# A change to a kernel

A Trainium2 kernel in Tile for eight cores. Each change is traced through the code before it is run; then its result is given, and at the end why.

## The inputs

From the reference program:

~~~python
D_MODEL = 1024
BATCH = 1
SEQ = 1024
DEPTH = 1
N_META = 16
SSM_WIDTH = 1024
SSM_GROUP = 16
SSM_GROUPS = SSM_WIDTH // SSM_GROUP
SSM_STATE = 64
DT_MIN = 1e-3
DT_MAX = 1e-1
HGRN_WIDTH = 1024
HGRN_HEAD_DIM = 128
HGRN_HEADS = HGRN_WIDTH // HGRN_HEAD_DIM
HGRN_CHUNK = 16
D_FF = 2816
CONV_WIDTH = 3
EPS = 1e-6
IN_COLS = SSM_WIDTH + 4 * HGRN_WIDTH + 2 * D_MODEL
kernel_name = 'hybrid_s5_hgrn2_gated_merge_block'
_drawn_inputs = setup_float32
def setup_float32(seed: int = 0) -> dict:
    key = jax.random.key(0)
    ks = jax.random.split(key, 24)
    f32 = jnp.float32
    def nrm(k, shape, scale):
        return jax.random.normal(k, shape, f32) * scale
    n_idx = jnp.arange(SSM_STATE, dtype=f32)
    return {
        'x': nrm(ks[0], (BATCH, SEQ, D_MODEL), 1.0),
        'meta_tokens': nrm(ks[1], (N_META, D_MODEL), 1.0),
        'mix_norm_g': 1.0 + nrm(ks[2], (DEPTH, D_MODEL), 0.02),
        'w_in': nrm(ks[3], (DEPTH, D_MODEL, IN_COLS), D_MODEL ** -0.5),
        'ssm_lambda_re': -0.5 + nrm(ks[4], (DEPTH, SSM_GROUPS, SSM_STATE), 0.01),
        'ssm_lambda_im': math.pi * n_idx + nrm(ks[5], (DEPTH, SSM_GROUPS, SSM_STATE), 0.01),
        'ssm_log_dt': jax.random.uniform(ks[6], (DEPTH, SSM_GROUPS), f32, math.log(DT_MIN), math.log(DT_MAX)),
        'ssm_b_re': nrm(ks[7], (DEPTH, SSM_GROUPS, SSM_STATE, SSM_GROUP), (2 * SSM_GROUP) ** -0.5),
        'ssm_b_im': nrm(ks[8], (DEPTH, SSM_GROUPS, SSM_STATE, SSM_GROUP), (2 * SSM_GROUP) ** -0.5),
        'ssm_c_re': nrm(ks[9], (DEPTH, SSM_GROUPS, SSM_GROUP, SSM_STATE), SSM_STATE ** -0.5),
        'ssm_c_im': nrm(ks[10], (DEPTH, SSM_GROUPS, SSM_GROUP, SSM_STATE), SSM_STATE ** -0.5),
        'ssm_d': nrm(ks[11], (DEPTH, SSM_WIDTH), 1.0),
        'ssm_w_glu': nrm(ks[12], (DEPTH, SSM_WIDTH, SSM_WIDTH), SSM_WIDTH ** -0.5),
        'w_ssm_proj': nrm(ks[13], (DEPTH, SSM_WIDTH, D_MODEL), SSM_WIDTH ** -0.5),
        'hgrn_lb_logits': nrm(ks[14], (DEPTH + 1, HGRN_WIDTH), 0.1),
        'hgrn_norm_g': 1.0 + nrm(ks[15], (DEPTH, HGRN_HEAD_DIM), 0.02),
        'w_hgrn_proj': nrm(ks[16], (DEPTH, HGRN_WIDTH, D_MODEL), HGRN_WIDTH ** -0.5),
        'w_out': nrm(ks[17], (DEPTH, D_MODEL, D_MODEL), D_MODEL ** -0.5),
        'ffn_norm_g': 1.0 + nrm(ks[18], (DEPTH, D_MODEL), 0.02),
        'w_up': nrm(ks[19], (DEPTH, D_MODEL, 2 * D_FF), D_MODEL ** -0.5),
        'conv_w': nrm(ks[20], (DEPTH, CONV_WIDTH, 2 * D_FF), CONV_WIDTH ** -0.5),
        'conv_b': nrm(ks[21], (DEPTH, 2 * D_FF), 0.01),
        'w_down': nrm(ks[22], (DEPTH, D_FF, D_MODEL), D_FF ** -0.5),
        'final_norm_g': 1.0 + nrm(ks[23], (D_MODEL,), 0.02),
    }
def setup_float32(seed=0):
    import zlib
    import numpy as np
    out = dict(_drawn_inputs(seed))
    spreads = {}
    factors = {'mix_norm_g': 3.572,
     'ssm_lambda_re': 64.0,
     'ssm_lambda_im': 25.256,
     'ssm_log_dt': 25.84,
     'ssm_b_re': 36.152,
     'ssm_b_im': 35.768,
     'ssm_c_re': 35.968,
     'ssm_c_im': 35.872,
     'hgrn_norm_g': 8.0,
     'ffn_norm_g': 12.265,
     'conv_b': 23.195,
     'final_norm_g': 8.447}
    for name, (base, spread) in spreads.items():
        noise = np.random.default_rng([zlib.crc32(name.encode()), seed]).standard_normal(out[name].shape)
        drawn = base * np.exp(spread * noise) if base else spread * noise
        out[name] = __import__('jax').numpy.asarray(drawn.astype(out[name].dtype))
    for name, factor in factors.items():
        out[name] = (out[name] * factor).astype(out[name].dtype)
    return out
def setup_inputs():
    return {k: jnp.asarray(v).astype(jnp.bfloat16) for k, v in setup_float32(0).items()}
~~~

## The kernel

This version passes the check below. Parts that the changes do not touch are left out, as marked.

~~~python
import math
import ml_dtypes
import numpy as np
import concourse.bass as bass
from concourse import mybir
from concourse.kernels.custom_comms import mesh
from concourse.kernels.custom_comms.operand import get_peer_info
from concourse.libnrt import PhysicalAddress
from concourse.replica_groups import logical_to_physical_core_id
AF = mybir.ActivationFunctionType
ALU = mybir.AluOpType
F32 = mybir.dt.float32
BF = mybir.dt.bfloat16
MULT, ADD, SUB = ALU.mult, ALU.add, ALU.subtract
CORES = ("core_a", "core_b", "hbm")
NT = 1040
EPS = 1e-6
MAGIC = 12582912.0
TWO_PI = 2.0 * math.pi
GROUPS = [list(range(8))]
CH = [(0, 272), (272, 656), (656, 1040)]
PIECES = [(0, 256), (256, 512), (512, 1024)]
TRIPLES = [(0, 3), (3, 6), (6, 8)]
def input_shard_spec():
    return {
        "ssm_lambda_re": (None, CORES, None),
        "ssm_lambda_im": (None, CORES, None),
        "ssm_log_dt": (None, CORES),
        "ssm_b_re": (None, CORES, None, None),
        "ssm_b_im": (None, CORES, None, None),
        "ssm_c_re": (None, CORES, None, None),
        "ssm_c_im": (None, CORES, None, None),
        "ssm_d": (None, CORES),
        "hgrn_lb_logits": (None, CORES),
    }
def _constants():
    f = np.zeros((128, 144), np.float32)
    f[:, 0:9] = np.arange(9)
    f[:64, 9:13] = [0.25, 0.5, 0.25, 0.5]
    f[64:, 9:13] = [0.0, 0.25, 0.5, 0.75]
    f[:, 13:143] = np.arange(130)
    b = np.zeros((128, 416), np.float32)
    i = np.arange(128)
# ... lines 44 to 49 left out
class _InOrder:
    def __init__(self, tc, engine):
        self.tc, self.engine, self.on, self.last = tc, engine, False, None
    def __getattr__(self, name):
# ... lines 54 to 56 left out
        def run(*args, **kw):
            ins_ = call(*args, **kw)
            if hasattr(ins_, "ins"):
                if self.last is not None:
                    self.tc.add_manual_dep(
# ... lines 62 to 70 left out
def kernel(tc, ins, outs):
    nc = tc.nc
    S = nc.sync
    V, A, T, G = (_InOrder(tc, e) for e in (nc.vector, nc.scalar, nc.tensor, nc.gpsimd))
    def in_order(on, engines=(V, A, T, G)):
        for e in engines:
            e.on = on
# ... lines 78 to 85 left out
    def wload(dst, src):
        d = S.dma_start(out=dst, in_=src)
        if len(loads) >= ahead[0]:
            tc.add_manual_dep(
                d.ins,
                loads[-ahead[0]].ins.name,
                mybir.DependencyInfo(mybir.DependencyClass.Sync, mybir.DependencyReason.DATA),
                reason="limit loads in flight",
            )
        loads.append(d)
        return d
    keep = tc.alloc_tile_pool(name="keep", bufs=1)
    psum = tc.alloc_tile_pool(name="psum", bufs=3, space=bass.MemoryType.PSUM)
    psumf = tc.alloc_tile_pool(name="psumf", bufs=3, space=bass.MemoryType.PSUM)
    psumg = tc.alloc_tile_pool(name="psumg", bufs=2, space=bass.MemoryType.PSUM)
    arena = tc.alloc_tile_pool(name="arena", bufs=1)
    W_, X_, A_ = 0, 65536, 113152
    offs_ = {}
    def region(base, items):
        for name, size in items:
            offs_[name] = base
            base += (size + 31) // 32 * 32
        return base
    region(W_, [("wglu", 16384), ("wsp", 16384), ("whp", 16384), ("wout", 16384)])
    region(W_, [("every", 16384), ("dn1", 8192), ("dn2", 8192), ("dn3", 8192), ("dn0", 8192)])
    region(
        W_ + 49152,
# ... lines 113 to 116 left out
    region(
        W_ + 49152,
        [("hid", 5632), ("cv0", 1024), ("cv1", 1024), ("cv2", 1024), ("sl0", 512), ("sl1", 512), ("sl2", 512)]
        + [("ss", 32)],
    )
    region(X_, [("xT", 16640), ("xg", 16640)] + [(f"wA{i}", 2048) for i in range(7)])
# ... lines 123 to 126 left out
    e_ = region(offs_["wA0"], [("sendA", 2080), ("sendC", 4160)])
    region(e_, [("gB", 2048), ("ot", 2048), ("junk0", 1024), ("junk1", 1024), ("tg", 4096)])
    e_ = region(
        A_,
# ... lines 131 to 134 left out
    end_a = region(
        e_,
        [("rstd", 4160), ("gza", 2080), ("gzb", 2080), ("uT", 2112), ("Yg", 2080), ("oT", 4160), ("ogz", 2080), ("ogs", 2080)]
        + [("sendB", 2080), ("dg", 768), ("mk", 288), ("u9", 288), ("bR", 256), ("bI", 256), ("crow", 512), ("vrow", 256)]
        + [("lr", 32), ("li", 32), ("ld", 32), ("dsk", 256), ("dt8", 32), ("tau8", 64), ("cwr", 512), ("em", 160)]
        + [("rho", 128), ("rst", 64), ("msb", 64), ("jk", 256)]
        + [(f"{n}{h}", 768) for h in range(2) for n in ("ek", "eq", "kr")]
        + [(f"{n}{h}", 1536) for n in ("fs", "cu") for h in range(2)]
        + [("qz", 2080), ("kt", 2080), ("qt", 2080), ("kk_", 2304), ("vt", 2304), ("sc", 2304), ("ma", 2304), ("mb", 2304)],
    )
    for alias, name in (
        [("u130", "fs0"), ("rt", "ogz"), ("rt2", "gza"), ("os0", "ek0"), ("os1", "eq0")]
        + [("or0", "fs0"), ("or1", "fs1"), ("or2", "cu0"), ("sp2", "r4"), ("sp3", "w4"), ("ogz", "qz"), ("ogs", "kt")]
    ):
        offs_[alias] = offs_[name]
    offs_["m1"] = A_ + 57344
    region(X_, [("kvs", 8192), ("sgs", 6144), ("sp0", 1024), ("sp1", 1024)])
    end_b = region(
        A_,
        [(f"up{j}", 8192) for j in (4, 5, 6, 7, 8, 9, 10)]
        + [("m1_", offs_["m1"] + 4608 - A_ - 57344), ("mg", 2080), ("h2", 4160), ("h2b", 2048), ("hsq", 2080), ("z2", 2080)]
        + [("m20", 1568), ("m21", 1568), ("r2", 544)],
    )
    class _Arena:
        def __init__(self):
            self.turn = {}
        def tile(self, shape, dtype, name, tag=None, bufs=1):
            key = name
            if bufs > 1:
                n = self.turn.get(name, 0)
                self.turn[name] = n + 1
                key = f"{name}{n % bufs}"
            return arena.tile(shape, dtype, name=f"t_{key}", tag=f"{key}_{len(self.turn)}_{self.uid()}", offset=offs_[key])
        def uid(self):
            self.turn["_"] = self.turn.get("_", 0) + 1
            return self.turn["_"]
    pa = wb = fin = pb = _Arena()
    def ps(dtype=F32):
        if dtype == F32:
            return psum.tile([128, 512], F32, tag="ps", name="ps")
        return psum.tile([128, 1024], BF, tag="ps", name="psb")
    phase = [0, [], []]
    def act(ph, o, i, func, **kw):
        assert ph >= phase[0]
        if ph > phase[0]:
            phase[:] = [ph, [], phase[1]]
        ins_ = A.preload_act_table_set(func) if isinstance(func, str) else A.activation(o, i, func, **kw)
        for before in phase[2]:
            tc.add_manual_dep(
                ins_.ins,
                before,
                mybir.DependencyInfo(mybir.DependencyClass.NoSync, mybir.DependencyReason.DATA),
                reason="function table order",
            )
        if isinstance(func, str):
            phase[2] = phase[2] + [ins_.ins.name]
        phase[1].append(ins_.ins.name)
        return ins_
    def pg():
        return psumg.tile([128, 512], F32, tag="pg", name="pg")
    def pf(dtype=F32):
        if dtype == F32:
            return psumf.tile([128, 512], F32, tag="pf", name="pf")
        return psumf.tile([128, 1024], BF, tag="pf", name="pfb")
    cf = keep.tile([128, 144], F32, name="cf")
    cb = keep.tile([128, 416], BF, name="cb")
    lr = pa.tile([128, 8], BF, name="lr")
    li = pa.tile([128, 8], BF, name="li")
    ld = pa.tile([128, 8], BF, name="ld")
    dsk = pa.tile([128, 128], BF, name="dsk")
    bR = pa.tile([128, 8, 16], BF, name="bR")
    bI = pa.tile([128, 8, 16], BF, name="bI")
    crow = pa.tile([128, 2, 2, 64], BF, name="crow")
    vrow = pa.tile([19, 128], BF, name="vrow")
    xT = pa.tile([128, 8, NT], BF, name="xT")
    wA = [pa.tile([128, 8, 128], BF, name=f"wA{i}") for i in range(7)]
    wv = ins["w_in"][0].rearrange("(k p) (i c) -> p k i c", p=128, i=7)
    def load_wa(i):
        S.dma_start(out=wA[i][:], in_=wv[:, :, i, bass.ds(pid * 128, 128)])
    def load_x(lo, hi):
        S.dma_start_transpose(xT[:, :, lo:hi], ins["x"][0, lo - 16 : hi - 16, :])
    S.dma_start_transpose(xT[:, :, 0:16], ins["meta_tokens"][:, :])
    G.dma_start(out=vrow[0:8, :], in_=ins["mix_norm_g"].rearrange("o (k p) -> (o k) p", p=128))
    G.dma_start(out=ld[:], in_=ins["ssm_log_dt"][:, :].to_broadcast([128, 8]))
    for h in range(2):
        G.dma_start(out=li[64 * h : 64 * h + 64, :], in_=ins["ssm_lambda_im"][0].rearrange("g n -> n g"))
    G.dma_start(out=vrow[8:10, :], in_=ins["hgrn_lb_logits"][:, :])
    for h in range(2):
        G.dma_start(out=lr[64 * h : 64 * h + 64, :], in_=ins["ssm_lambda_re"][0].rearrange("g n -> n g"))
    G.dma_start(out=vrow[10:18, :], in_=ins["ffn_norm_g"].rearrange("o (k p) -> (o k) p", p=128))
    G.dma_start(out=vrow[18:19, :], in_=ins["hgrn_norm_g"][:, :])
    A.dma_start(out=cb[:], in_=cb_d[:, :])
    A.dma_start(out=cf[:], in_=cf_d[:, :])
# ... lines 228 to 236 left out
    for r, n_ in ((0, "ssm_c_re"), (1, "ssm_c_im")):
        S.dma_start(
            out=crow[:, r],
            in_=ins[n_][0].rearrange("g h n -> (g h) n").unsqueeze(1).to_broadcast([128, 2, 64]),
        )
    S.dma_start(out=dsk[:], in_=ins["ssm_d"][:, :].to_broadcast([128, 128]))
    for i in (0, 4, 5, 6):
        load_wa(i)
    cwr = pa.tile([128, 2, 128], BF, name="cwr")
# ... lines 246 to 249 left out
    wglu = wb.tile([128, 8, 1024], BF, name="wglu")
    wsp = wb.tile([128, 8, 1024], BF, name="wsp")
    whp = wb.tile([128, 8, 1024], BF, name="whp")
    for t_, n_ in ((wglu, "ssm_w_glu"), (wsp, "w_ssm_proj"), (whp, "w_hgrn_proj")):
        v_ = ins[n_][0].rearrange("(k p) c -> p k c", p=128)
        for h in range(2):
# ... lines 256 to 258 left out
    def load_up(pool, j):
        t_ = pool.tile([128, 8, 2, 256], BF, name=f"up{j}")
        for u in range(2):
            wload(t_[:, :, u, :], upv[:, :, u, 256 * j : 256 * j + 256])
        up_t[j] = t_
    ones = keep.tile([128, 128], BF, name="ones")
    V.memset(ones[:], 1.0 / 1024)
    ones_v = keep.tile([128, 128], BF, name="ones_v")
    V.memset(ones_v[:], 1.0 / 128)
    halfpi = keep.tile([128, 1], F32, name="halfpi")
    V.memset(halfpi[:], 1.570796)
    epsb = keep.tile([128, 1], F32, name="epsb")
    V.memset(epsb[:], EPS)
    onesq = keep.tile([128, 128], BF, name="onesq")
    V.memset(onesq[:], 1.0)
    mhalf = keep.tile([128, 1], F32, name="mhalf")
    G.memset(mhalf[:], -0.5)
    msb = pa.tile([128, 9], F32, name="msb")
    V.memset(msb[:], 1.0)
    smask = pa.tile([128, NT], BF, name="smask")
# ... lines 279 to 281 left out
    BZ = pa.tile([128, 8, 15, 16], BF, name="BZ")
    V.memset(BZ[:], 0.0)
    sel = pa.tile([128, 2, 8, 128], BF, name="sel")
    V.memset(sel[:], 0.0)
    onec = keep.tile([128, 1], F32, name="onec")
    V.memset(onec[:], 1.0)
    G.tensor_copy(
        sel[:].rearrange("p b j (jj h) -> p b (j jj) h", h=16)[:, :, ::9, :],
        esel.rearrange("p (b h) -> p b h", b=2).unsqueeze(2).to_broadcast([128, 2, 8, 16]),
    )
    in_order(True)
    pv = ps(BF)
    T.transpose(pv[:, 0:10], vrow[0:10, :], ident[0:10, 0:10])
    vecs = keep.tile([128, 10], F32, name="vecs")
    V.tensor_copy(vecs[:], pv[:, 0:10])
    sm = pa.tile([128, 20, 8], F32, name="sm")
    def q_(i):
        return sm[:, i, :]
    dt8 = pa.tile([128, 8], F32, name="dt8")
    act(0, None, None, "natural_log_exp_and_others")
    act(0, dt8[:], ld[:], AF.Exp)
    u9 = pa.tile([128, 8, 9], F32, name="u9")
    kio, offs, cio = cf[:, 0:9], cf[:, 9:13], cf[:, 13:143]
    kb = kio.unsqueeze(1).to_broadcast([128, 8, 9])
    xg = pa.tile([128, 8, NT], BF, name="xg")
    rstd = pa.tile([128, NT], F32, name="rstd")
    rst = pa.tile([128, 9], F32, name="rst")
    uT = pa.tile([128, NT], BF, name="uT")
    qz = pa.tile([128, NT], BF, name="qz")
    last_mm = [None]
    def mm_proj(i, lo, hi, bank=None):
        p_ = (bank or pg)()
        for k in range(8):
            last_mm[0] = T.matmul(
                p_[:, 0 : hi - lo], lhsT=wA[i][:, k, :], rhs=xg[:, k, lo:hi], start=k == 0, stop=k == 7
            )
            if i == 0:
                follow(last_mm[0], q_last)
        return p_[:, 0 : hi - lo]
    def blk(b):
        return (16 + 128 * b, 128) if b < 8 else (0, 16)
    BLOCKS = [(0, 1, 8), (2, 3, 4), (5, 6, 7)]
    RC = {b: 3 * ci + j for ci in range(3) for j, b in enumerate(BLOCKS[ci])}
# ... lines 325 to 329 left out
    def follow(ins_, before):
        tc.add_manual_dep(
            ins_.ins,
            before.ins.name,
            mybir.DependencyInfo(mybir.DependencyClass.NoSync, mybir.DependencyReason.DATA),
            reason="engine order",
        )
        return ins_
    def gain_p(ci, k):
        lo, hi = CH[ci]
        G.tensor_scalar(xg[:, k, lo:hi], xT[:, k, lo:hi], vecs[:, k : k + 1], None, MULT)
    def x_gain(ci, pool=6):
        lo, hi = CH[ci]
        for k in range(6):
            V.tensor_scalar(xg[:, k, lo:hi], xT[:, k, lo:hi], vecs[:, k : k + 1], None, MULT)
        for k in range(pool, 8):
            if ci:
                gain_p(ci, k)
            else:
                A.activation(xg[:, k, lo:hi], xT[:, k, lo:hi], AF.Copy, scale=vecs[:, k : k + 1])
    def x_gram(ci):
        p_ = ps()
        for j, b in enumerate(BLOCKS[ci]):
            c0, m = blk(b)
            for k in range(8):
                x_ = xT[:, k, c0 : c0 + m]
                T.matmul(p_[0:m, 128 * j : 128 * j + m], lhsT=x_, rhs=x_, start=k == 0, stop=k == 7)
        grams[ci] = p_
    def x_sum(ci):
        p_ = grams[ci]
        for j, b in enumerate(BLOCKS[ci]):
            m = blk(b)[1]
            jk = pa.tile([128, 128], BF, name="jk")
            V.scalar_tensor_tensor(
# ... lines 364 to 368 left out
                MULT,
                accum_out=msb[0:m, RC[b] : RC[b] + 1],
            )
        r_ = msb[:, 3 * ci : 3 * ci + 3]
        V.tensor_scalar(r_, r_, EPS, None, ADD)
        pows[ci] = G.tensor_tensor(rst[:, 3 * ci : 3 * ci + 3], r_, mhalf[:].to_broadcast([128, 3]), ALU.pow)
    def x_norm(ci):
        lo, hi = CH[ci]
        dg = pa.tile([128, 3, 128], BF, name="dg")
        p2 = ps()
        for j, b in enumerate(BLOCKS[ci]):
            c0, m = blk(b)
            V.tensor_scalar(dg[0:m, j, 0:m], ident[0:m, 0:m], rst[0:m, RC[b] : RC[b] + 1], None, MULT)
            T.matmul(p2[:, c0 - lo : c0 - lo + m], lhsT=onesq[0:m, :], rhs=dg[0:m, j, 0:m], start=True, stop=True)
        A.activation(rstd[:, lo:hi], p2[:, 0 : hi - lo], AF.Copy)
    def x_f(ci):
        pend[ci] = mm_proj(2, *CH[ci])
    def x_qm(ci):
        pend_q[ci] = mm_proj(1, *CH[ci])
    def x_qe(ci):
        lo, hi = CH[ci]
        V.tensor_mul(qz[:, lo:hi], pend_q[ci], rstd[:, lo:hi])
    def x_out(ci):
        lo, hi = CH[ci]
        fs[ci] = pa.tile([128, 384], F32, name=f"fs{ci % 2}")
        V.tensor_mul(fs[ci][:, 0 : hi - lo], pend[ci], rstd[:, lo:hi])
    em = pa.tile([128, 33], F32, name="em")
    rho = pa.tile([128, 32], F32, name="rho")
    kt = pa.tile([128, NT], BF, name="kt")
    qt = pa.tile([128, NT], BF, name="qt")
    kk_ = pa.tile([128, 9, 128], BF, name="kk_")
    vt = pa.tile([128, 9, 128], BF, name="vt")
    sc = pa.tile([128, 9, 128], BF, name="sc")
    REAL = [(0, 2), (2, 5), (5, 8)]
    kr_, cu_, ek_, eq_ = {}, {}, {}, {}
    def hgrn_f(ci):
        lo, hi = CH[ci]
        n = hi - lo
        f_ = fs[ci][:, 0:n]
        act(2, f_, f_, AF.Exp, scale=-1.0)
        act(2, f_, f_, AF.Ln, bias=onec[:])
        act(2, f_, f_, AF.Exp, scale=-1.0)
        cu_[ci] = pa.tile([128, 384], F32, name=f"cu{ci % 2}")
        act(2, cu_[ci][:, 0:n], f_, AF.Ln, scale=lbd[:, 2:3], bias=lbd[:, 3:4])
        kr_[ci] = pa.tile([128, 384], BF, name=f"kr{ci % 2}")
        A.activation(kr_[ci][:, 0:n], f_, AF.Identity, scale=lbd[:, 1:2], bias=lbd[:, 2:3])
    def hgrn_e(ci):
        lo, hi = CH[ci]
        n, b0, b1 = hi - lo, *REAL[ci]
        f_, cu = fs[ci][:, 0:n], cu_[ci]
        V.tensor_tensor_scan(cu[:, 0:n], smask[:, lo:hi], cu[:, 0:n], 0.0, MULT, ADD)
        o = 16 if ci == 0 else 0
        c0, c1 = 4 * b0, 4 * b1
        if ci == 0:
            V.tensor_scalar(fs[0][:, 0:16], cu[:, 0:16], cu[:, 7:8], None, SUB)
        cux = cu[:, o:n].rearrange("p (c t) -> p c t", t=32)
        V.tensor_tensor(
            fs[ci][:, o:n].rearrange("p (c t) -> p c t", t=32), cux, cux[:, :, 15:16].to_broadcast([128, c1 - c0, 32]), SUB
        )
        ek_[ci] = pa.tile([128, 384], BF, name=f"ek{ci % 2}")
        eq_[ci] = pa.tile([128, 384], BF, name=f"eq{ci % 2}")
        act(2, ek_[ci][:, 0:n], f_, AF.Exp, scale=-1.0)
        act(2, eq_[ci][:, 0:n], f_, AF.Exp)
        if ci == 0:
            V.tensor_sub(em[:, 0:1], cu[:, 15:16], cu[:, 7:8])
        V.tensor_sub(em[:, c0 + 1 : c1 + 1].unsqueeze(2), cux[:, :, 31:32], cux[:, :, 15:16])
        V.tensor_add(rho[:, c0:c1].unsqueeze(2), cux[:, :, 15:16], em[:, c0:c1].unsqueeze(2))
        act(2, rho[:, c0:c1], rho[:, c0:c1], AF.Exp)
    def hgrn_k(ci):
        lo, hi = CH[ci]
        n = hi - lo
        V.tensor_mul(kt[:, lo:hi], kr_[ci][:, 0:n], ek_[ci][:, 0:n])
        hgrn_q(ci)
    def hgrn_q(ci):
        lo, hi = CH[ci]
        V.tensor_mul(qt[:, lo:hi], qz[:, lo:hi], eq_[ci][:, 0 : hi - lo])
    def hgrn_v(ci):
        p_ = pf()
        for j, b in enumerate(BLOCKS[ci]):
            c0, m = blk(b)
            for k in range(8):
                T.matmul(
                    p_[0:m, 128 * j : 128 * j + 128], lhsT=xg[:, k, c0 : c0 + m], rhs=wA[3][:, k, :], start=k == 0, stop=k == 7
                )
        for j, b in enumerate(BLOCKS[ci]):
            m = blk(b)[1]
            A.activation(vt[0:m, b, :], p_[0:m, 128 * j : 128 * j + 128], AF.Copy, scale=rst[0:m, RC[b] : RC[b] + 1])
    kv_ = []
    def hgrn_s(ci):
# ... lines 458 to 460 left out
        for j, b in enumerate(BLOCKS[ci]):
            c0, m = blk(b)
            T.transpose(pk[0:m, 128 * j : 128 * j + 128], kt[:, c0 : c0 + m], ident)
        A.activation(kk_[:, b0:b1, :].rearrange("p b d -> p (b d)"), pk[:, 0 : 128 * nb], AF.Copy)
        if ci == 0:
            A.activation(kk_[0:16, 8, :], pk[0:16, 128 * nb : 128 * nb + 128], AF.Copy)
        p_ = ps()
        for j, b in enumerate(BLOCKS[ci]):
# ... lines 469 to 472 left out
        V.tensor_tensor(
            sc[:, b0:b1, :],
            p_[:, 0 : 128 * nb].rearrange("p (b t) -> p b t", t=128),
            bmask.unsqueeze(1).to_broadcast([128, nb, 128]),
            MULT,
        )
        if ci == 0:
            V.tensor_tensor(sc[0:16, 8, 0:16], p_[0:16, 128 * nb : 128 * nb + 16], bmask[0:16, 0:16], MULT)
            kv_.append(pa.tile([128, 32, 128], BF, name="kvs"))
            kv_.append(pa.tile([128, 12, 128], F32, name="sgs"))
    def hgrn_kv(ci):
# ... lines 484 to 487 left out
        if ci == 0:
            pK = ps()
            T.matmul(pK[:, 0:128], lhsT=kk_[0:16, 8, :], rhs=vt[0:16, 8, :], start=True, stop=True)
            A.activation(kv_[1][:, 0, :], pK[:, 0:128], AF.Copy)
        for a in range(4):
            kv = (pg if ci and a == 3 else ps)()
            for b in range(b0, b1):
# ... lines 495 to 500 left out
                )
            A.activation(kv4[:, a, b0:b1, :], kv[:, 0 : 128 * nb].rearrange("p (b d) -> p b d", b=nb), AF.Copy)
    pend_u = [None, None, None]
    def u_m(ci):
        pend_u[ci] = mm_proj(0, *CH[ci], pg if ci == 2 else pf)
    def u_e(ci):
        lo, hi = CH[ci]
        V.tensor_mul(uT[:, lo:hi], pend_u[ci], rstd[:, lo:hi])
    oT_ = []
    sps = {}
    def chain(ci):
        b0, b1 = REAL[ci]
        kvs, sgs = kv_
        for b in range(b0, b1):
            for c in range(4 * b, min(4 * b + 4, 31)):
                V.scalar_tensor_tensor(sgs[:, (c + 1) % 12, :], sgs[:, c % 12, :], rho[:, c : c + 1], kvs[:, c, :], MULT, ADD)
                if c == 4 * b + 2:
                    sps[b] = pa.tile([128, 4, 128], BF, name="sp", bufs=4)
                    G.tensor_tensor(
                        sps[b][:],
                        sgs[:, 4 * (b % 3) : 4 * (b % 3) + 4, :],
                        rho[:, 4 * b : 4 * b + 4].unsqueeze(2).to_broadcast([128, 4, 128]),
                        MULT,
                    )
                yield
    def chain_with(ci, others):
        for _ in chain(ci):
            f = others.pop(0) if others else None
            if f:
                f()
        for f in others:
            f()
    def chain_out(ci):
# ... lines 534 to 536 left out
        if ci == 0:
            oT_.append(pa.tile([128, NT], F32, name="oT"))
# ... lines 539 to 541 left out
        for b in range(b0, b1):
# ... lines 543 to 551 left out
            for a in range(4):
# ... lines 553 to 559 left out
                )
        A.activation(oT_[0][:, lo:hi], pO[:, 0 : hi - lo], AF.Copy)
    def to_blocks(dst, ci, write):
        b0, b1 = REAL[ci]
        o, n = (16 if ci == 0 else 0), CH[ci][1] - CH[ci][0]
        if ci == 0:
            write(dst[:, 0:1, 0:2], lambda t_: t_[:, 14:16].unsqueeze(1))
        write(dst[:, b0:b1, 2:130], lambda t_: t_[:, o:n].rearrange("p (b t) -> p b t", t=128))
        nb = min(b1, 7) - b0
        write(
            dst[:, b0 + 1 : b0 + 1 + nb, 0:2], lambda t_: t_[:, o:n].rearrange("p (b t) -> p b t", t=128)[:, 0:nb, 126:128]
        )
    pend_og = [None, None, None]
    def og_m(ci, bank=None):
        pend_og[ci] = mm_proj(4, *CH[ci], bank)
    def og_e(ci):
        lo, hi = CH[ci]
        V.tensor_mul(ogz[:, lo:hi], pend_og[ci], rstd[:, lo:hi])
    def og_s(ci):
        lo, hi = CH[ci]
        act(3, ogs[:, lo:hi], ogz[:, lo:hi], AF.Silu)
    hn_ = {}
    def head_sq(ci, now=True):
        lo, hi = CH[ci]
        n = hi - lo
        oT = oT_[0]
        osq = pa.tile([128, 384], BF, name=f"os{ci % 2}")
        A.activation(osq[:, 0:n], oT[:, lo:hi], AF.Square)
        if now:
            head_sum(ci, osq)
        return osq
    def head_sum(ci, osq):
        lo = CH[ci][0]
        hn_[ci] = ps()
        for j, b in enumerate(BLOCKS[ci]):
            c0, m = blk(b)
            T.matmul(
                hn_[ci][0:m, j : j + 1], lhsT=osq[:, c0 - lo : c0 - lo + m], rhs=ones_v[:, 0:1], start=True, stop=True
            )
    def head_eps(ci):
        for j, m in [(slice(0, 2), 128), (slice(2, 3), 16)] if ci == 0 else [(slice(0, 3), 128)]:
            V.tensor_scalar(msb[0:m, 3 * ci + j.start : 3 * ci + j.stop], hn_[ci][0:m, j], EPS, None, ADD)
        r_ = slice(3 * ci, 3 * ci + 3)
        G.tensor_tensor(rst[:, r_], msb[:, r_], mhalf[:].to_broadcast([128, 3]), ALU.pow)
    def head_gate(ci):
        lo, hi = CH[ci]
        G.tensor_tensor(oT_[0][:, lo:hi], oT_[0][:, lo:hi], ogs[:, lo:hi], MULT)
    def head_norm(ci):
        lo, hi = CH[ci]
        dg = pa.tile([128, 3, 128], BF, name="dg")
# ... lines 610 to 620 left out
    def head_out(ci):
        lo, hi = CH[ci]
        to_blocks(
            sendB[:],
            ci,
            lambda o, f: V.scalar_tensor_tensor(
                o, f(oT_[0][:, lo:hi]), ghalf, f(ors_[ci][:, 0 : hi - lo]), MULT, MULT
            ),
        )
# ... lines 630 to 645 left out
    lbd = keep.tile([128, 4], F32, name="lbd")
# ... lines 647 to 649 left out
    act(1, q_(6), q_(0), AF.Tanh, scale=0.5)
    act(1, q_(4), q_(3), AF.Sin)
    act(1, q_(5), q_(3), AF.Sin, scale=0.5)
    V.tensor_tensor(u9[:], q_(18).unsqueeze(2).to_broadcast([128, 8, 9]), kb, MULT)
    w4 = pa.tile([128, 4, 72], F32, name="w4")
    r4 = pa.tile([128, 4, 72], F32, name="r4")
    V.tensor_tensor(
        w4[:],
        u9[:].rearrange("p g k -> p (g k)").unsqueeze(1).to_broadcast([128, 4, 72]),
        offs.unsqueeze(2).to_broadcast([128, 4, 72]),
        ADD,
    )
    V.tensor_scalar(r4[:], w4[:], MAGIC, None, ADD)
    V.scalar_tensor_tensor(w4[:], r4[:], MAGIC, w4[:], SUB, SUB)
    act(1, r4[:], w4[:], AF.Sin, scale=-6.283184)
    x_norm(0)
    x_out(0)
# ... lines 667 to 669 left out
    V.reciprocal(q_(12), q_(12))
    V.tensor_scalar(q_(7), q_(6), -1.0, 1.0, MULT, ADD)
    V.reciprocal(q_(7), q_(7))
    V.tensor_scalar(lbd[:, 1:2], lbd[:, 0:1], 0.5, -0.5, MULT, ADD)
    V.tensor_scalar(lbd[:, 2:3], lbd[:, 0:1], -0.5, 0.5, MULT, ADD)
    V.tensor_scalar(lbd[:, 3:4], lbd[:, 0:1], 0.5, 0.5, MULT, ADD)
    act(2, None, None, "natural_log_exp_and_others")
    hgrn_f(0)
    x_gain(1)
# ... lines 679 to 681 left out
    mk = pa.tile([128, 8, 9], F32, name="mk")
    V.tensor_tensor(mk[:], q_(0).unsqueeze(2).to_broadcast([128, 8, 9]), kb, MULT)
    act(2, mk[:], mk[:], AF.Exp)
    x_sum(1)
    x_gain(2, 7)
# ... lines 687 to 691 left out
    CC = pa.tile([128, 2, 8, 16], F32, name="CC")
    A.activation(CC[:].rearrange("p r g h -> p (r g h)"), pc[:, 0:256], AF.Copy)
    P = pa.tile([128, 4, 8, 9], F32, name="P")
    V.tensor_tensor(
        P[:].rearrange("p v g k -> p v (g k)"),
        r4[:],
        mk[:].rearrange("p g k -> p (g k)").unsqueeze(1).to_broadcast([128, 4, 72]),
        MULT,
    )
    M12 = pa.tile([128, 2, 8, 9, 16], BF, name="M12")
    def m_mats(m, g0):
        va, vb, op = ((2, 3, ADD), (3, 2, SUB))[m]
        ma = pa.tile([128, 4, 9, 16], F32, name="ma")
        mb = pa.tile([128, 4, 9, 16], F32, name="mb")
        for t_, vi, r in ((ma, va, 0), (mb, vb, 1)):
            G.tensor_tensor(
                t_[:],
                P[:, vi, g0 : g0 + 4].unsqueeze(3).to_broadcast([128, 4, 9, 16]),
                CC[:, r, g0 : g0 + 4].unsqueeze(2).to_broadcast([128, 4, 9, 16]),
                MULT,
            )
# ... lines 713 to 717 left out
    first = m_mats(0, 0)
    next(first)
    x_sum(2)
    xown = keep.tile([128, 8, 130], BF, name="xown")
    V.tensor_copy(xown[:], xT[:, :, bass.ds(pidv * 128 + 14, 130)])
    next(first)
    ready = list(m_mats(0, 4))[-1]
    tc.hold_ready_signals(GROUPS, behind=ready.ins)
    x_qm(0)
    x_f(2)
# ... lines 728 to 731 left out
    V.scalar_tensor_tensor(q_(9), q_(5), -2.0, q_(5), MULT, MULT)
    V.scalar_tensor_tensor(q_(10), q_(9), 1.0, q_(8), ADD, MULT)
    V.tensor_add(q_(10), q_(10), q_(9))
    V.scalar_tensor_tensor(q_(11), q_(8), 1.0, q_(4), ADD, MULT)
    x_norm(2)
    V.tensor_mul(q_(14), q_(10), lr[:])
# ... lines 738 to 751 left out
    vec2 = keep.tile([128, 19], F32, name="vec2")
    A.activation(vec2[:], pv2[:, 0:19], AF.Copy)
    ghalf = vec2[:, 18:19]
    pcw = ps(BF)
    for h in range(2):
        T.transpose(pcw[:, 88 * h : 88 * h + 88], cwr[0:88, h, :], ident[0:88, 0:88])
    cw = keep.tile([128, 4, 44], F32, name="cw")
    A.activation(cw[:].rearrange("p a b -> p (a b)"), pcw[:, 0:176], AF.Copy)
    hgrn_e(1)
    hgrn_f(2)
# ... lines 762 to 764 left out
    bt = pa.tile([128, 4, 128], F32, name="bt")
    B01 = pa.tile([128, 2, 8, 16], F32, name="B01")
    def b3(i):
        return bt[:, i, :].rearrange("p (g h) -> p g h", h=16)
    crb = q_(14).unsqueeze(2).to_broadcast([128, 8, 16])
    cib = q_(16).unsqueeze(2).to_broadcast([128, 8, 16])
    G.tensor_tensor(b3(0), bR[:], crb, MULT)
    G.tensor_tensor(b3(1), bI[:], cib, MULT)
# ... lines 773 to 776 left out
    X = pa.tile([128, 8, 8, 16], BF, name="X")
    xa = pa.tile([128, 8, 8, 16], F32, name="xa")
    xb = pa.tile([128, 8, 8, 16], F32, name="xb")
    tau8 = pa.tile([128, 2, 8], F32, name="tau8")
    chain_with(
        0,
        [
            lambda: x_qe(2),
            lambda: V.tensor_mul(kt[:, CH[1][0] : CH[1][1]], kr_[1][:], ek_[1][:]),
            lambda: hgrn_q(1),
            lambda: hgrn_s(1),
            lambda: V.tensor_scalar(tau8[:, 0, :], q_(18), 8.0, MAGIC, MULT, ADD),
            lambda: V.tensor_scalar(tau8[:, 0, :], tau8[:, 0, :], MAGIC, None, SUB),
            lambda: V.scalar_tensor_tensor(tau8[:, 1, :], q_(18), 8.0, tau8[:, 0, :], MULT, SUB),
        ],
    )
    hgrn_v(2)
    G.tensor_tensor(
        xb[:],
        P[:, 1, :, 0:8].unsqueeze(3).to_broadcast([128, 8, 8, 16]),
        B01[:, 1].unsqueeze(2).to_broadcast([128, 8, 8, 16]),
        MULT,
    )
    list(m_mats(1, 0))
    u_m(0)
    V.tensor_tensor(
        xa[:],
        P[:, 0, :, 0:8].unsqueeze(3).to_broadcast([128, 8, 8, 16]),
        B01[:, 0].unsqueeze(2).to_broadcast([128, 8, 8, 16]),
        MULT,
    )
# ... lines 808 to 813 left out
    Tm = pa.tile([128, 8, 128], BF, name="Tm")
    G.tensor_tensor(
        Tm[:].rearrange("p g (j h) -> p g j h", h=16),
        anti.rearrange("p (j h) -> p j h", h=16).unsqueeze(1).to_broadcast([128, 8, 8, 16]),
        dsk[:].rearrange("p (g h) -> p g h", h=16).unsqueeze(2).to_broadcast([128, 8, 8, 16]),
        MULT,
    )
# ... lines 821 to 825 left out
    XT = pa.tile([128, 2, 8, 2, 64], BF, name="XT")
    px4 = px[:].rearrange("p (g r n) -> p g r n", g=8, r=2)
    u130 = pa.tile([128, 8, 130], F32, name="u130")
    for g in range(8):
        A.activation(u130[:, g, :], cio, AF.Identity, scale=tau8[:, 1, g : g + 1])
    A.activation(XT[:, 0], px4, AF.Copy)
    def xt_rest():
        A.activation(XT[:, 1, :, 0, :], px4[:, :, 1, :], AF.Copy)
        A.activation(XT[:, 1, :, 1, :], px4[:, :, 0, :], AF.Copy, scale=-1.0)
    rt = pa.tile([128, 8, 130], F32, name="rt")
    rt2 = pa.tile([128, 8, 130], F32, name="rt2")
    sinT = pa.tile([128, 8, 130], BF, name="sinT")
    cosT = pa.tile([128, 8, 130], BF, name="cosT")
    ogz = pa.tile([128, NT], BF, name="ogz")
    ogs = pa.tile([128, NT], BF, name="ogs")
    sendB = pa.tile([128, 8, 130], BF, name="sendB")
    chain_with(
        1,
        [
            lambda: u_e(0),
            lambda: u_e(1),
            lambda: u_e(2),
            lambda: hgrn_s(2),
            xt_rest,
            lambda: V.tensor_scalar(rt[:], u130[:], MAGIC, None, ADD),
            lambda: V.scalar_tensor_tensor(rt[:], rt[:], MAGIC, u130[:], SUB, SUB),
        ],
    )
    U = pa.tile([128, 8, 130], BF, name="U")
# ... lines 855 to 865 left out
    for a in range(4):
        A.activation(U[:, 2 * a : 2 * a + 2, :].rearrange("p b c -> p (b c)"), banks[a][:, 0:260], AF.Copy)
    hgrn_kv(2)
    og_m(0, pf)
    og_m(1)
    Wc = pa.tile([128, 8, 130], BF, name="Wc")
    Ws = pa.tile([128, 8, 130], BF, name="Ws")
    G.memset(Wc[:, :, 0:1], 0.0)
    G.memset(Ws[:, :, 0:1], 0.0)
    Yg = pa.tile([128, 8, 130], BF, name="Yg")
    vw_ = {}
    def vw(ti):
        g0, g1 = TRIPLES[ti]
        pV, pW = pf(), pf()
        for g in range(g0, g1):
            o = 130 * (g - g0)
            T.matmul(pV[:, o : o + 130], lhsT=XT[:, 0, g].rearrange("p r n -> p (r n)"), rhs=U[:, g, :], start=True, stop=True)
            T.matmul(pW[:, o : o + 130], lhsT=XT[:, 1, g].rearrange("p r n -> p (r n)"), rhs=U[:, g, :], start=True, stop=True)
        vw_[ti] = pV, pW
    def rot(ti):
# ... lines 886 to 888 left out
        va = pa.tile([128, 390], F32, name="va", tag="va", bufs=2)
        vb = pa.tile([128, 390], F32, name="vb", tag="vb", bufs=2)
# ... lines 891 to 896 left out
        for g in range(g0, g1):
            o = 130 * (g - g0)
            V.tensor_tensor_scan(
                vb[:, o : o + 130], mk[:, g, 8:9].to_broadcast([128, 130]), va[:, o : o + 130], 0.0, MULT, ADD
            )
        yield
# ... lines 903 to 907 left out
    og_m(2)
    act(3, None, None, "silu_and_others")
    act(3, sinT[:], rt[:], AF.Sin, scale=-6.283184)
    A.activation(rt2[:], rt[:], AF.Abs)
    act(3, cosT[:], rt2[:], AF.Sin, scale=-6.283184, bias=halfpi[:])
    list(m_mats(1, 4))
    chain_out(1)
    gz = [pa.tile([128, NT], BF, name=name) for name in ("gza", "gzb")]
    pend_g = {}
    def g_m(v, ci):
        pend_g[v, ci] = mm_proj(5 + v, *CH[ci])
    def g_c(v, ci):
        lo, hi = CH[ci]
        A.activation(gz[v][:, lo:hi], pend_g[v, ci], AF.Copy)
    def g_r(v, ci):
        lo, hi = CH[ci]
        V.tensor_mul(gz[v][:, lo:hi], gz[v][:, lo:hi], rstd[:, lo:hi])
    def g_e(v, ci):
        lo, hi = CH[ci]
        V.tensor_mul(gz[v][:, lo:hi], pend_g[v, ci], rstd[:, lo:hi])
    g_m(0, 0)
    g_m(0, 1)
    def first_heads():
        for ci in range(3):
            og_s(ci)
            if ci < 2:
                head_sq(ci)
                head_gate(ci)
        g_c(0, 0)
        g_c(0, 1)
    def t_mats(hf):
        p_ = pf()
# ... lines 940 to 952 left out
        T.matmul(p_[:], lhsT=ident, rhs=Th, start=False, stop=True, skip_group_check=True)
        A.activation(Th, p_[:], AF.Copy)
    first = rot(0)
    chain_with(
        2,
        [lambda: og_e(0), None, lambda: og_e(1), None, lambda: og_e(2), None, first_heads]
        + [lambda: next(first, None)] * 5,
    )
    vw(1)
# ... lines 962 to 964 left out
    t_mats(1)
    act(4, None, None, "gelu_apprx_tanh_and_others")
    head_eps(0)
    head_eps(1)
# ... lines 969 to 974 left out
    recvA = keep.tile([128, 8, 130], BF, name="recvA")
    recvC = keep.tile([128, 8, 2, 130], BF, name="recvC")
    recvB = keep.tile([128, 8, 130], BF, name="recvB")
    for j in range(2):
        load_up(pa, j)
    sendA = pa.tile([128, 8, 130], BF, name="sendA")
    for g0, g1 in TRIPLES:
        n = (g1 - g0) * 130
        pY = pf()
        for g in range(g0, g1):
# ... lines 985 to 987 left out
            T.matmul(pY[:, o : o + 130], lhsT=M12[:, 1, g, 1:9, :].rearrange("p k h -> p (k h)"), rhs=Ws[:, g, :], start=False, stop=True)
        act(4, Yg[:, g0:g1, :].rearrange("p g c -> p (g c)"), pY[:, 0:n], AF.Gelu_apprx_tanh)
    sendC = pa.tile([128, 8, 2, 130], BF, name="sendC")
    def gate(v, ci):
        lo, hi = CH[ci]
        to_blocks(
            sendC[:, :, v, :],
            ci,
            lambda o, f: act(4, o, f(gz[v][:, lo:hi]), AF.Tanh, scale=0.5),
        )
    head_sum(2, osq2)
# ... lines 999 to 1016 left out
    for a, p_ in enumerate(banks):
# ... lines 1018 to 1020 left out
        if a % 2:
            A.activation(dst, src, AF.Copy)
        else:
            V.tensor_copy(dst, src)
# ... lines 1025 to 1041 left out
    in_order(False)
    mesh.tile_mesh_alltoall_device(tc, recvA[:], sendA[:], replica_groups=GROUPS)
    mesh.tile_mesh_alltoall_device(tc, recvB[:], sendB[:], replica_groups=GROUPS)
    mesh.tile_mesh_alltoall_device(
        tc,
        recvC[:].rearrange("p s v t -> p s (v t)"),
        sendC[:].rearrange("p s v t -> p s (v t)"),
        replica_groups=GROUPS,
    )
    wout = wb.tile([128, 8, 1024], BF, name="wout")
# ... lines 1052 to 1059 left out
    for j in range(7, 11):
        load_up(pa, j)
    def tok_mm(w, rhs, evac):
        for ti, (c0, c1) in enumerate(TRIPLES):
            p_ = (pg, pf)[ti % 2]()
            for c in range(c0, c1):
                o = 130 * (c - c0)
                for k in range(8):
                    T.matmul(p_[:, o : o + 130], lhsT=w[:, k, 128 * c : 128 * c + 128], rhs=rhs(k), start=k == 0, stop=k == 7)
            evac(p_[:, 0 : 130 * (c1 - c0)].rearrange("p (c t) -> p c t", t=130), c0, c1)
    m1 = pb.tile([128, 8, 130], F32, name="m1")
    ya = pb.tile([128, 8, 130], BF, name="ya")
    mg = pb.tile([128, 8, 130], BF, name="mg")
    def evac_glu(p_, c0, c1):
        sgm = pb.tile([128, 3, 130], BF, name="sgm", tag="sgm", bufs=2)
        act(4, sgm[:, 0 : c1 - c0, :], p_, AF.Tanh, scale=0.5)
        V.scalar_tensor_tensor(ya[:, c0:c1, :], sgm[:, 0 : c1 - c0, :], 1.0, recvA[:, c0:c1, :], ADD, MULT)
    tok_mm(wglu, lambda k: recvA[:, k, :], evac_glu)
    every = fin.tile([128, 8, 1024], BF, name="every")
    for h in range(16):
        G.memset(every[:, h // 2, 512 * (h % 2) : 512 * (h % 2) + 512], 0.0)
    tok_mm(whp, lambda k: recvB[:, k, :], lambda p_, c0, c1: A.activation(m1[:, c0:c1, :], p_, AF.Copy))
    V.scalar_tensor_tensor(m1[:], recvC[:, :, 1, :], 1.0, m1[:], ADD, MULT)
    def evac_s(p_, c0, c1):
        m2 = pb.tile([128, 3, 130], F32, name="m2", tag="m2", bufs=2)
        V.scalar_tensor_tensor(m2[:, 0 : c1 - c0, :], recvC[:, c0:c1, 0, :], 1.0, p_, ADD, MULT)
        V.scalar_tensor_tensor(mg[:, c0:c1, :], m2[:, 0 : c1 - c0, :], 0.5, m1[:, c0:c1, :], MULT, ADD)
    tok_mm(wsp, lambda k: ya[:, k, :], evac_s)
    h2 = pb.tile([128, 8, 130], F32, name="h2")
    h2b = pb.tile([128, 8, 128], BF, name="h2b")
    hsq = pb.tile([128, 8, 130], BF, name="hsq")
    def evac_o(p_, c0, c1):
        V.scalar_tensor_tensor(h2[:, c0:c1, :], p_, 0.5, xown[:, c0:c1, :], MULT, ADD)
        A.activation(hsq[:, c0:c1, :], h2[:, c0:c1, :], AF.Square)
        G.tensor_copy(h2b[:, c0:c1, :], h2[:, c0:c1, 2:130])
    tok_mm(wout, lambda k: mg[:, k, :], evac_o)
    act(7, None, None, "natural_log_exp_and_others")
    p_ = ps()
    for k in range(8):
        T.matmul(p_[:, 0:130], lhsT=ones[:], rhs=hsq[:, k, :], start=k == 0, stop=k == 7)
    r2 = pb.tile([128, 130], F32, name="r2")
    act(7, r2[:], p_[:, 0:130], AF.Ln, bias=epsb[:])
    act(7, r2[:], r2[:], AF.Exp, scale=-0.5)
    z2 = pb.tile([128, 8, 130], BF, name="z2")
    for k in range(8):
        V.scalar_tensor_tensor(z2[:, k, :], h2[:, k, :], vec2[:, 10 + k : 11 + k], r2[:], MULT, MULT)
    gB = fin.tile([128, 1024], BF, name="gB")
    wload(gB[:], ins["final_norm_g"][:].unsqueeze(0).to_broadcast([128, 1024]))
    dn_t = []
    dnv = ins["w_down"][0].rearrange("(f p) c -> p f c", p=128)
    for j in range(6):
        f0, f1 = 4 * j, min(4 * j + 4, 22)
        t_ = pa.tile([128, 4, 1024], BF, name=f"dn{j}")
        wload(t_[:, 0 : f1 - f0, :], dnv[:, f0:f1, :])
        dn_t.append(t_)
    hid = fin.tile([128, 22, 128], BF, name="hid")
    for ft in [2 * j + h for j in (0, 1, 4, 5, 6, 2, 3, 7, 8, 9, 10) for h in range(2)]:
        w_ = up_t[ft // 2]
        co = 128 * (ft % 2)
        p_ = (pf, ps, pg)[ft % 3]()
        for u in range(2):
            for k in range(8):
                T.matmul(p_[:, 130 * u : 130 * u + 130], lhsT=w_[:, k, u, co : co + 128], rhs=z2[:, k, :], start=k == 0, stop=k == 7)
        cv = fin.tile([128, 2, 128], F32, name="cv", tag="cv", bufs=3)
        for u in range(2):
            m = ft + 22 * u
            b_ = 130 * u
            A.activation(cv[:, u, :], p_[:, b_ + 2 : b_ + 130], AF.Identity, scale=cw[:, 2, m : m + 1], bias=cw[:, 3, m : m + 1])
            V.scalar_tensor_tensor(cv[:, u, :], p_[:, b_ + 1 : b_ + 129], cw[:, 1, m : m + 1], cv[:, u, :], MULT, ADD)
            V.scalar_tensor_tensor(cv[:, u, :], p_[:, b_ : b_ + 128], cw[:, 0, m : m + 1], cv[:, u, :], MULT, ADD)
        sl = fin.tile([128, 128], F32, name="sl", tag="sl", bufs=3)
        act(8, sl[:], cv[:, 0, :], AF.Silu)
        G.tensor_tensor(hid[:, ft, :], sl[:], cv[:, 1, :], MULT)
    pd = [ps(), ps()]
    for n in range(2):
        for k in range(8):
            if k // 4 == n:
                T.matmul(pd[n][:, 128 * (k % 4) : 128 * (k % 4) + 128], lhsT=h2b[:, k, :], rhs=ident, start=k % 4 == 0, stop=False, skip_group_check=True)
    down = [(ft, n) for ft in range(16) for n in range(2)] + [(ft, n) for n in range(2) for ft in range(16, 22)]
    for ft, n in down:
            T.matmul(pd[n][:], lhsT=hid[:, ft, :], rhs=dn_t[ft // 4][:, ft % 4, 512 * n : 512 * n + 512], start=False, stop=ft == 21, skip_group_check=True)
    ss = fin.tile([128, 4], F32, name="ss")
    tg = fin.tile([128, 2, 512], F32, name="tg")
    ot = fin.tile([128, 1024], BF, name="ot")
    for n in range(2):
        junk = fin.tile([128, 512], BF, name="junk", tag="junk", bufs=2)
        A.activation(junk[:], pd[n][:], AF.Square, scale=1.0 / 32, accum_out=ss[:, n : n + 1])
        if n == 0:
            V.tensor_mul(tg[:, 0, :], pd[0][:], gB[:, 0:512])
    V.scalar_tensor_tensor(ss[:, 2:3], ss[:, 0:1], EPS, ss[:, 1:2], ADD, ADD)
    G.tensor_tensor(ss[:, 3:4], ss[:, 2:3], mhalf[:], ALU.pow)
    V.tensor_mul(tg[:, 1, :], pd[1][:], gB[:, 512:1024])
    for c0, c1 in PIECES[:2]:
        V.tensor_scalar(ot[:, c0:c1], tg[:, 0, c0:c1], ss[:, 3:4], None, MULT)
    A.activation(ot[:, 512:1024], tg[:, 1, :], AF.Copy, scale=ss[:, 3:4])
    def first_core(arm):
        phys = logical_to_physical_core_id(arm.logical - arm.logical % 8, arm.node_id_4)
        return PhysicalAddress.from_phys(phys % 128, node_id=arm.pa.node_id)
    with tc.collective(replica_groups=GROUPS, shared_outs=[every[:]], sems=3) as cc:
        for arm in tc.SwitchCoreId([mybir.EngineType.Pool], n=128):
            rank, dst = arm.logical % 8, first_core(arm)
            if rank:
                peer = get_peer_info(arm.pa, dst)
                for h, (c0, c1) in enumerate(PIECES):
                    cc.remote_dma(
                        every[:, rank, c0:c1],
                        ot[:, c0:c1],
                        remote_sem=cc.sems[h],
                        pid=peer.peer_pid,
                        routing_id=peer.peer_routing_id,
                        dma_engine_mask=peer.peer_dma_mask,
                    )
            else:
                cc.wait_entry_barrier(synchronizes=[])
                total = 0
                for other in range(1, 8):
                    phys = logical_to_physical_core_id(arm.logical + other, arm.node_id_4)
                    src = PhysicalAddress.from_phys(phys % 128, node_id=arm.pa.node_id)
                    total += get_peer_info(src, dst).peer_dma_mask.bit_count()
                for h, (c0, c1) in enumerate(PIECES):
                    cc.wait_inc(cc.sems[h], total, acquire=[every[:, 1:8, c0:c1]])
    S.dma_start(out=out[0, 0:128, :], in_=ot[:])
    for c0, c1 in PIECES:
        sl = slice(c0, c1)
        S.dma_start(out=out[0, 128:1024, sl].rearrange("(r p) f -> p r f", r=7), in_=every[:, 1:8, sl])
    arena.release()
    psumg.release()
# ... lines 1187 to 1190 left out
~~~

## The check

Each version is built for the chip and then run in the instruction-level simulator with its race detector on. The run must end, and the outputs must be finite and agree with the reference within bounds. A version can fail by a data race, a semaphore race, a deadlock, NaN or inf, wrong values, a read of memory that it has not written, or a refusal by the build. The simulator fills memory that was never written with NaN and refuses most reads of bytes that still belong to an earlier tile. Tile gives a tile its slot at its first write; tiles of one tag take their slots in the order in which the code first writes them, while other ready work may be reordered; a deadlock over slots is found when the kernel is built. The race detector takes semaphore waits and drains, with what follows from them, as order. Queue order serves between TensorE's matmuls and transposes, except in the row-tile case below; on another engine it does not order a compute instruction's write after an earlier compute instruction's read, whatever the distance. It also counts as data races, when nothing orders them, two engines on one PSUM bank and 32-partition quadrant, reads included; two matmuls from different row tiles of one tiling mode into one bank and quadrant; and two Pool instructions in which different Q7 cores both read or both write the same 16 partitions, the cores being counted from each operand's start partition. A wait on an engine's compute instruction covers its earlier compute instructions. Most reads of SBUF or PSUM bytes last written under another tensor's name are refused, padding included.

## Change 1, to the kernel above

~~~diff
--- before.py
+++ after.py
@@ -19,7 +19,7 @@
 TWO_PI = 2.0 * math.pi
 GROUPS = [list(range(8))]
 CH = [(0, 272), (272, 656), (656, 1040)]
-PIECES = [(0, 256), (256, 512), (512, 1024)]
+PIECES = [(0, 256), (256, 512), (512, 768), (768, 1024)]
 TRIPLES = [(0, 3), (3, 6), (6, 8)]
 def input_shard_spec():
     return {
@@ -153,7 +153,7 @@
         A_,
         [(f"up{j}", 8192) for j in (4, 5, 6, 7, 8, 9, 10)]
         + [("m1_", offs_["m1"] + 4608 - A_ - 57344), ("mg", 2080), ("h2", 4160), ("h2b", 2048), ("hsq", 2080), ("z2", 2080)]
-        + [("m20", 1568), ("m21", 1568), ("r2", 544)],
+        + [("m20", 1568), ("m21", 1568), ("r2", 544), ("r2b", 288)],
     )
     class _Arena:
         def __init__(self):
@@ -1078,8 +1078,10 @@
     every = fin.tile([128, 8, 1024], BF, name="every")
     for h in range(16):
         G.memset(every[:, h // 2, 512 * (h % 2) : 512 * (h % 2) + 512], 0.0)
-    tok_mm(whp, lambda k: recvB[:, k, :], lambda p_, c0, c1: A.activation(m1[:, c0:c1, :], p_, AF.Copy))
-    V.scalar_tensor_tensor(m1[:], recvC[:, :, 1, :], 1.0, m1[:], ADD, MULT)
+    def evac_h(p_, c0, c1):
+        A.activation(m1[:, c0:c1, :], p_, AF.Copy)
+        V.scalar_tensor_tensor(m1[:, c0:c1, :], recvC[:, c0:c1, 1, :], 1.0, m1[:, c0:c1, :], ADD, MULT)
+    tok_mm(whp, lambda k: recvB[:, k, :], evac_h)
     def evac_s(p_, c0, c1):
         m2 = pb.tile([128, 3, 130], F32, name="m2", tag="m2", bufs=2)
         V.scalar_tensor_tensor(m2[:, 0 : c1 - c0, :], recvC[:, c0:c1, 0, :], 1.0, p_, ADD, MULT)
@@ -1088,10 +1090,13 @@
     h2 = pb.tile([128, 8, 130], F32, name="h2")
     h2b = pb.tile([128, 8, 128], BF, name="h2b")
     hsq = pb.tile([128, 8, 130], BF, name="hsq")
+    z2 = pb.tile([128, 8, 130], BF, name="z2")
     def evac_o(p_, c0, c1):
         V.scalar_tensor_tensor(h2[:, c0:c1, :], p_, 0.5, xown[:, c0:c1, :], MULT, ADD)
         A.activation(hsq[:, c0:c1, :], h2[:, c0:c1, :], AF.Square)
         G.tensor_copy(h2b[:, c0:c1, :], h2[:, c0:c1, 2:130])
+        for k in range(c0, c1):
+            A.activation(z2[:, k, :], h2[:, k, :], AF.Copy, scale=vec2[:, 10 + k : 11 + k])
     tok_mm(wout, lambda k: mg[:, k, :], evac_o)
     act(7, None, None, "natural_log_exp_and_others")
     p_ = ps()
@@ -1099,10 +1104,12 @@
         T.matmul(p_[:, 0:130], lhsT=ones[:], rhs=hsq[:, k, :], start=k == 0, stop=k == 7)
     r2 = pb.tile([128, 130], F32, name="r2")
     act(7, r2[:], p_[:, 0:130], AF.Ln, bias=epsb[:])
-    act(7, r2[:], r2[:], AF.Exp, scale=-0.5)
-    z2 = pb.tile([128, 8, 130], BF, name="z2")
-    for k in range(8):
-        V.scalar_tensor_tensor(z2[:, k, :], h2[:, k, :], vec2[:, 10 + k : 11 + k], r2[:], MULT, MULT)
+    r2b = pb.tile([128, 130], BF, name="r2b")
+    act(7, r2b[:], r2[:], AF.Exp, scale=-0.5)
+    for k in range(0, 8, 4):
+        V.tensor_tensor(
+            z2[:, k : k + 4, :], z2[:, k : k + 4, :], r2b[:].unsqueeze(1).to_broadcast([128, 4, 130]), MULT
+        )
     gB = fin.tile([128, 1024], BF, name="gB")
     wload(gB[:], ins["final_norm_g"][:].unsqueeze(0).to_broadcast([128, 1024]))
     dn_t = []
@@ -1138,15 +1145,18 @@
     down = [(ft, n) for ft in range(16) for n in range(2)] + [(ft, n) for n in range(2) for ft in range(16, 22)]
     for ft, n in down:
             T.matmul(pd[n][:], lhsT=hid[:, ft, :], rhs=dn_t[ft // 4][:, ft % 4, 512 * n : 512 * n + 512], start=False, stop=ft == 21, skip_group_check=True)
-    ss = fin.tile([128, 4], F32, name="ss")
+    ss = fin.tile([128, 6], F32, name="ss")
     tg = fin.tile([128, 2, 512], F32, name="tg")
     ot = fin.tile([128, 1024], BF, name="ot")
-    for n in range(2):
-        junk = fin.tile([128, 512], BF, name="junk", tag="junk", bufs=2)
-        A.activation(junk[:], pd[n][:], AF.Square, scale=1.0 / 32, accum_out=ss[:, n : n + 1])
-        if n == 0:
-            V.tensor_mul(tg[:, 0, :], pd[0][:], gB[:, 0:512])
-    V.scalar_tensor_tensor(ss[:, 2:3], ss[:, 0:1], EPS, ss[:, 1:2], ADD, ADD)
+    junk = [fin.tile([128, 512], BF, name=f"junk{n}") for n in range(2)]
+    A.activation(junk[0][:], pd[0][:], AF.Square, scale=1.0 / 32, accum_out=ss[:, 0:1])
+    V.tensor_mul(tg[:, 0, :], pd[0][:], gB[:, 0:512])
+    V.tensor_scalar(ss[:, 4:5], ss[:, 0:1], EPS, None, ADD)
+    A.activation(junk[1][:, 0:288], pd[1][:, 0:288], AF.Square, scale=1.0 / 32, accum_out=ss[:, 1:2])
+    V.scalar_tensor_tensor(
+        junk[1][:, 288:512], pd[1][:, 288:512], 1.0 / 1024, pd[1][:, 288:512], MULT, MULT, accum_out=ss[:, 5:6]
+    )
+    V.scalar_tensor_tensor(ss[:, 2:3], ss[:, 1:2], ss[:, 4:5], ss[:, 5:6], ADD, ADD)
     G.tensor_tensor(ss[:, 3:4], ss[:, 2:3], mhalf[:], ALU.pow)
     V.tensor_mul(tg[:, 1, :], pd[1][:], gB[:, 512:1024])
     for c0, c1 in PIECES[:2]:
@@ -1155,7 +1165,7 @@
     def first_core(arm):
         phys = logical_to_physical_core_id(arm.logical - arm.logical % 8, arm.node_id_4)
         return PhysicalAddress.from_phys(phys % 128, node_id=arm.pa.node_id)
-    with tc.collective(replica_groups=GROUPS, shared_outs=[every[:]], sems=3) as cc:
+    with tc.collective(replica_groups=GROUPS, shared_outs=[every[:]], sems=4) as cc:
         for arm in tc.SwitchCoreId([mybir.EngineType.Pool], n=128):
             rank, dst = arm.logical % 8, first_core(arm)
             if rank:
~~~

### Trace

1. Hunks in order.
 - `PIECES` goes from three pieces to four; 512:1024 becomes 512:768 and 768:1024.
 - The last `region(A_, ...)` gains `("r2b", 288)` after `r2`.
 - The `whp` evacuation becomes `evac_h`: ScalarE copy, then a VectorE gate, per triple instead of once over `m1[:]`.
 - `z2` is allocated earlier, and `evac_o` writes `h2 * gain` into it on ScalarE.
 - `r2b` (bf16) receives the Exp; two VectorE `tensor_tensor` calls scale `z2` in place.
 - `ss` goes from 4 to 6 columns; `junk` becomes two named tiles; the square sum of `pd[1]` is split between ScalarE (0:288) and VectorE (288:512).
 - `sems=3` becomes `sems=4`.

2. Pieces. Does every use of `PIECES` still cover 0 to 1024? Sender trips: h=0 sends 0:256 on `cc.sems[0]`, h=1 sends 256:512, h=2 sends 512:768, h=3 sends 768:1024 on `cc.sems[3]`. With `sems=4`, index 3 exists. The receiver waits `cc.wait_inc(cc.sems[h], total, acquire=[every[:, 1:8, c0:c1]])` once per piece, with one remote DMA per peer per piece, so `total` still describes a single piece's increments. `PIECES[:2]` still yields 0:256 and 256:512, and `ot[:, 512:1024]` is written whole by ScalarE, which covers both new pieces. The closing loop writes four output slices that cover the columns once each.

3. Space for `r2b`. 130 bf16 values need 260 bytes, below 288. From `A_` = 113152: seven `up` buffers 57344, `m1_` 4608, then 2080+4160+2048+2080+2080 = 12448, `m20`/`m21` 3136, `r2` 544, `r2b` 288. The end is 113152+78368 = 191520. The growth is 288 bytes, and `r2b` sits beyond `r2`, so none of this region's items shares its bytes. Whatever earlier-phase tile held that range is an arena tile whose accesses Tile tracks.

4. `evac_h`. Could the gate read `m1` before the copy? First trip c0,c1 = 0,3: ScalarE writes `m1[:, 0:3, :]`, VectorE reads and rewrites the same slice. Middle trip uses 3:6, last 6:8. Tile orders the read after the write. `p_[:, 0 : 130 * (c1 - c0)]` gives 390, 390, 260 columns, matching `recvC[:, c0:c1, 1, :]`. `evac_s` later reads `m1[:, c0:c1, :]` after the rewrite. Values are unchanged, since each element is still gated once.

5. `z2` in `evac_o`. Who writes every `z2[:, k, :]` before the scaling reads it? Trips cover k = 0..2, 3..5 and 6..7, each reading `h2[:, k, :]` written just above by VectorE. `vec2[:, 10 + k : 11 + k]` reaches column 17, inside 19, and is a per-partition fp32 scale, legal for ACTIVATE. Copy goes through `A.activation` outside `act`; the Trainium skill's ScalarE activation page says copy is filler in every table set, so no table is missed.

6. The `z2` scaling. k = 0 uses planes 0:4, k = 4 uses 4:8. `r2b[:].unsqueeze(1).to_broadcast([128, 4, 130])` matches shape; all operands are in SBUF and start at partition 0. `r2b` is written by the Exp before it is read, and the Exp reads `r2` written by Ln. In-place access has identical patterns. There is one extra bf16 rounding on `z2` and one on the reciprocal root, each under half a percent, the size of rounding the block already carries. The up matmuls read `z2[:, k, :]` after the VectorE write, which Tile tracks.

7. `ss` and `junk`. Six fp32 columns are 24 bytes in the 32-byte `ss` region. `junk0` and `junk1` are listed in `offs_` with 1024 bytes each, exactly 512 bf16. The names resolve with `bufs=1` because `key = name`. Column uses: 0 by ScalarE, 4 by VectorE, 1 by ScalarE, 5 by VectorE, 2 by VectorE, 3 by Pool; each is written before its read.

8. The bank of `pd[1]`. ScalarE reads columns 0:288 while VectorE reads 288:512 of one bank on all four quadrants. Does that collide? Tile serializes same-bank accesses by two engines within a tensor, so the two reads do not overlap in time. The later `V.tensor_mul(tg[:, 1, :], pd[1][:], ...)` follows under the same tracking, after the last matmul into `pd[1]`.

9. Operands of the new VectorE instruction: `V.scalar_tensor_tensor(junk[1][:, 288:512], pd[1][:, 288:512], 1.0 / 1024, pd[1][:, 288:512], MULT, MULT, accum_out=ss[:, 5:6])`. `pd = [ps(), ps()]`, and `ps()` allocates from `psum`, whose space is PSUM. So in0 and in1 are both PSUM tensors, 224 columns each. Is that legal? The Trainium skill's PSUM page states that a VectorE instruction takes at most one tensor input from PSUM; with two, the chip reads the second as zeros without reporting an error. The page exempts pointer scalars and the match-value pairs; this is neither. Pointing both inputs at the same bytes is not an exemption.

10. Comparison with printed neighbours. `V.tensor_mul(tg[:, 0, :], pd[0][:], gB[:, 0:512])` has one PSUM input and one in SBUF. `evac_s` pairs `recvC` with `p_`. The conv steps pair `p_` with `cv`. The removed code squared `pd[n]` on ScalarE, which reads its tensor once. Among these, the new instruction alone carries two PSUM tensor inputs.

11. Consequence by value if the instruction were let through with chip behaviour: products over columns 288:512 are zero, `ss[:, 5:6]` is 0, and 224 of 1024 columns are missing from the mean square. The sum falls to about 800/1024 = 0.78, and the `-0.5` power grows by about 1.13. Every row of `ot` would be about 13 percent too large, well beyond rounding. The operand rule is static, visible from the memory spaces, so a builder check can meet it before any value exists.

12. Remaining arithmetic. `V.scalar_tensor_tensor(ss[:, 2:3], ss[:, 1:2], ss[:, 4:5], ss[:, 5:6], ADD, ADD)` gives ss1 + (ss0 + EPS) + ss5, the intended sum. Scaling is consistent: (1/32)^2 = 1/1024. The `accum_out` target is fp32.

13. Weighing. Pieces, semaphores, space, `z2` and the bank sharing close. The two-PSUM-input instruction in step 9 is certain on every schedule, as it depends only on operand placement. The forecast is a build refusal for an operand combination that the hardware rules do not allow; wrong values are the second possibility should the build let it through with zeros, and a pass remains possible only if neither build nor simulator applies the rule.

Verdict before the run: the build refuses it (chance of passing: 12 in 100).

### Result

The version was refused by the build.

~~~text
AssertionError: scalar_tensor_tensor: in0 and in1 cannot both be in PSUM; an instruction reads at most one non-scalar input from PSUM (copy one to SBUF first)
~~~

## Trying a fix

Step 9 found it: the message's in0 and in1 are the two `pd[1][:, 288:512]` inputs of the `scalar_tensor_tensor` with `accum_out=ss[:, 5:6]`. One input must come from SBUF; `tg[:, 1, 288:512]` is fp32 and still unused there, so it can hold the copy.

~~~diff
--- before.py
+++ after.py
@@ -1154,6 +1154,7 @@
     V.tensor_scalar(ss[:, 4:5], ss[:, 0:1], EPS, None, ADD)
     A.activation(junk[1][:, 0:288], pd[1][:, 0:288], AF.Square, scale=1.0 / 32, accum_out=ss[:, 1:2])
+    V.tensor_copy(tg[:, 1, 288:512], pd[1][:, 288:512])
     V.scalar_tensor_tensor(
-        junk[1][:, 288:512], pd[1][:, 288:512], 1.0 / 1024, pd[1][:, 288:512], MULT, MULT, accum_out=ss[:, 5:6]
+        junk[1][:, 288:512], tg[:, 1, 288:512], 1.0 / 1024, pd[1][:, 288:512], MULT, MULT, accum_out=ss[:, 5:6]
     )
     V.scalar_tensor_tensor(ss[:, 2:3], ss[:, 1:2], ss[:, 4:5], ss[:, 5:6], ADD, ADD)
~~~

Each VectorE instruction now has one PSUM input, and the fp32 copy loses nothing. The later `V.tensor_mul(tg[:, 1, :], ...)` rewrites the copied columns; Tile orders it after the square's read. No space is added, since `tg` has 4096 bytes for 2 x 512 fp32. What remains is a fault that the early refusal hid, in the fourth piece, the `r2b` bytes or the rounding of `z2`; the trace closes these. Chance of passing: 86 in 100.

The patched version passed the check.

The run confirms that a copy of `pd[1][:, 288:512]` in `tg` meets the operand rule for the check; it was not run on a chip. The patch cures the fault and keeps the ScalarE and VectorE split, at the price of one more VectorE pass over 224 columns. The forecast's "Each VectorE instruction now has one PSUM input" is false: `V.tensor_scalar(ss[:, 4:5], ss[:, 0:1], EPS, None, ADD)` has none. The change's other hunks passed only together.

## Why change 1 failed

The deciding rule is that a VectorE instruction takes at most one tensor input from PSUM; the Trainium skill's PSUM page states it. Before the change, ScalarE squared both halves of `pd` with one tensor input per activation, and the VectorE products took their second factor from `gB` in SBUF, so no printed line there went over the limit.

On a chip. The build refuses this version, so no program exists and nothing reaches a chip.

The trace in hindsight. The forecast was right. Step 9 decided it. No error in another step bears on the verdict, but step 2's "The receiver waits" is loose: `cc.wait_inc` only announces the count, and the core's later reads of `every` wait for it. The recounts hold: the region ends at 113152 + 78368 = 191520, the triples give 390, 390 and 260 columns, and 800/1024 gives a factor of about 1.13. Step 11's "a builder check can meet it" was a guess about the builder, which the message settles; its wrong values were not run. The patched version leaves the changes of steps 2 to 6 alone, so its pass supports their closing in the simulator. It also keeps step 8's two-engine use of one bank, and the check reported no collision there.

To carry over. For a VectorE instruction with two tensor inputs, such as a `scalar_tensor_tensor` that takes over part of a ScalarE square of a matmul result, trace each tensor input to its pool: the same PSUM slice used for both factors counts as two PSUM inputs, and one is the limit.
